# A change to a kernel

A Trainium2 kernel in raw Bass. Each change is traced through the code before it is run; then its result is given, and at the end why.

## The inputs

From the reference program:

~~~python
D_MODEL = 1024
BATCH = 1
SEQ = 512
DEPTH = 1
D_MIX = D_MODEL
D_LRU = D_MIX // 2
LRU_HEADS = 8
LRU_HEAD_DIM = D_LRU // LRU_HEADS
CONV_WIDTH = 4
LRU_C = 8.0
D_FOURIER = D_MIX - D_LRU
FOURIER_GROUPS = 4
FOURIER_GROUP_DIM = D_FOURIER // FOURIER_GROUPS
D_IN_PROJ = 2 * D_LRU + D_FOURIER
N_EXPERTS = 16
CAPACITY_FACTOR = 2
D_FF_EXPERT = 2 * D_MODEL
EPS = 1e-6
CHUNK = 64
LEFT_CHUNKS = 8
BAND_CHUNKS = LEFT_CHUNKS + 1
BAND = BAND_CHUNKS * CHUNK
N_HEADS = 8
HEAD_DIM = 64
ATTN_WIDTH = N_HEADS * HEAD_DIM
MAX_REL = 128
N_REL = CHUNK + MAX_REL
ATTN_SCALE = 1.0 / math.sqrt(HEAD_DIM)
NEG_INF = -1e30
SSM_WIDTH = 512
SSM_GROUP = 16
SSM_GROUPS = SSM_WIDTH // SSM_GROUP
SSM_STATE = 64
DT_MIN = 0.001
DT_MAX = 0.1
NORM_EPS = 1e-6
IN_COLS = 4 * ATTN_WIDTH + 2 * SSM_WIDTH + 2 * D_MODEL
SPLITS = list(np.cumsum([ATTN_WIDTH, ATTN_WIDTH, ATTN_WIDTH, ATTN_WIDTH, SSM_WIDTH, SSM_WIDTH, D_MODEL])[:])
_drawn_inputs = setup_inputs
def setup_inputs(seed=0):
    out = dict(first_inputs(seed))
    for name, value in second_inputs(seed + 1).items():
        if name != "x":
            out[name + "_2"] = value
    return out
def setup_inputs(seed=0):
    import zlib
    import numpy as np
    out = dict(_drawn_inputs(seed))
    spreads = {}
    factors = {'norm1_g': 3.136,
     'conv_b': 2.914,
     'lru_ba_f': 8.0,
     'lru_bx_f': 8.0,
     'lru_ba_b': 8.0,
     'lru_bx_b': 8.0,
     'norm2_g': 3.665,
     'normf_g': 2.712,
     'norm_gain_2': 8.0,
     'rel_bias_2': 8.0,
     'ssm_a_re_2': 64.0,
     'ssm_a_im_2': 64.0,
     'ssm_log_dt_2': 64.0,
     'ssm_b_re_2': 64.0,
     'ssm_b_im_2': 64.0,
     'ssm_c_re_2': 64.0,
     'ssm_c_im_2': 64.0,
     'b_glu_2': 53.947,
     'gate_bias_2': 40.359,
     'final_gain_2': 7.792}
    for name, (base, spread) in spreads.items():
        noise = np.random.default_rng([zlib.crc32(name.encode()), seed]).standard_normal(out[name].shape)
        drawn = base * np.exp(spread * noise) if base else spread * noise
        out[name] = __import__('jax').numpy.asarray(drawn.astype(out[name].dtype))
    for name, factor in factors.items():
        out[name] = (out[name] * factor).astype(out[name].dtype)
    return out
~~~

## The kernel

This version passes the check below. Parts that the changes do not touch are left out, as marked.

~~~python
from contextlib import ExitStack
import numpy as np
import concourse.bass as bass
from concourse import mybir
f32, f32r = mybir.dt.float32, mybir.dt.float32r
ALU = mybir.AluOpType
ACT = mybir.ActivationFunctionType
AX = mybir.AxisListType.X
P = 128
S = 512
D = 1024
TT = S // P
KT = D // P
LRU = D // 2
CT = LRU // P
CONV = 4
CONV_LEFT = CONV // 2
NE = 16
CAP = 2 * S // NE
# ... lines 20 to 29 left out
GRP, SG, NS = 32, 16, 64
T8 = P // SG
NCH = S // T8
# ... lines 33 to 41 left out
UNIT = 2048
RING = 12
RING2 = 3
B1_UNITS = 12
WIDE = 2 * UNIT
E_UNITS = 12
WIDE_RING = RING // 2
EARLY = 3
# ... lines 50 to 54 left out
TINY = -float(np.finfo(np.float32).tiny)
# ... lines 56 to 75 left out
        self.bank_full, self.unit_used = bank_full, unit_used
# ... lines 77 to 94 left out
def build(nc, x, cols_d, cst_d, wbd_d, w_in, dft_s, earlier_d, w_out, w_gate, w_up, w_down, gf_d, w_in2, relp,
          bc_d, w_glu, w_ao, w_so, w_out2, gfin_d, out, u_dram, y_dram, x_dram, l_dram):
    with ExitStack() as ctx:
        base = (nc.sbuf_base + 31) // 32 * 32
        ends = {}
        def area(name, off, *shape, parts=P, dtype=f32):
            n = int(np.prod(shape))
            assert off >= 0 and off + n <= SBUF, (name, off + n)
            ends[name] = off + -(-n // 8) * 8
            v = nc.alloc_sbuf_tensor_at(name, [P, n], dtype, offset=base + 4 * off)[0:parts, :]
            if len(shape) == 1:
                return v
            letters = "abcd"[:len(shape)]
            return v.rearrange(f"p ({' '.join(letters)}) -> p {' '.join(letters)}",
                               **dict(zip(letters[1:], shape[1:])))
        def area_r(name, off, *shape):
            return area(name, off, *shape, dtype=f32r)
        def flat(v):
            return v.rearrange("p a b -> p (a b)")
        ring = [area(f"ring{s}", s * UNIT, UNIT) for s in range(RING)]
        ring_r = [area_r(f"ring{s}_r", s * UNIT, UNIT) for s in range(RING)]
        wide = [area(f"wide{s}", s * WIDE, WIDE) for s in range(WIDE_RING)]
        xres = area("xres", RING * UNIT, TT, D)
        nrm = area("nrm", ends["xres"], TT, D)
        hT = area("hT", ends["nrm"], KT, S)
        hT_hi = area_r("hT_hi", ends["nrm"], KT, S)
        hT_lo = area_r("hT_lo", ends["xres"], KT, S)
        added, turned_rows = nrm, xres
        hT_lo2 = area_r("hT_lo2", RING * UNIT, KT, S)
        extra = area("extra", ends["xres"], WIDE)
# ... lines 125 to 135 stand in the diff
        def col(name, i=0, n=1):
            return cols[:, COL[name] + i:COL[name] + i + n]
        mixT = area("mixT", Z, 2 * CT, S)
# ... lines 139 to 156 stand in the diff
        mid_lo = area_r("mid_lo", ends["mid_hi"], CT, P)
        aff = area("aff", Z, TT, NE + 2)
        posT = area("posT", ends["aff"], TT, NE + 2)
        sel = area("sel", ends["posT"], TT, CAP)
        gsel = area("gsel", ends["sel"], TT, 2, CAP)
        gselT = area("gselT", ends["gsel"], TT, P)
# ... lines 163 to 167 left out
        eo = area("eo", ends["actT"], 512)
        counted = area("counted", ends["gsel"], S)
# ... lines 170 to 173 left out
        slot_x2 = area("slot_x2", 11 * UNIT, 512)
        chosenT = area_r("chosenT", ends["gsel"], S)
        slot_hi, slot_lo = (area_r(n, ends["th"] + i * 512, 512) for i, n in enumerate(("slot_hi", "slot_lo")))
        lent = area("lent", ends["xinT"], WIDE)
# ... lines 178 to 189 stand in the diff
        zaT = area("zaT", 3 * UNIT, CT, S)
        zsT = area("zsT", 11 * UNIT, CT, S)
        gaT = area("gaT", 6 * UNIT, KT, S)
        assert ends["gaT"] <= RING * UNIT
        hi_b2 = [ring_r[s] for s in B2_HI]
        att_a = area("att_a", ends["xres"], 10 * P)
        att_b = area("att_b", ends["att_a"], 6 * P)
        att_c = area("att_c", 8 * UNIT, 4 * P)
        pT_b = area("pT_b", ends["att_c"], 10 * P)
        assert ends["pT_b"] <= 9 * UNIT
# ... lines 200 to 216 left out
        hbd = area("hbd", ends["ybuf"], 2, CGP, 2, NCH)
        tmp = area("tmp", ends["hbd"], 2, 512)
        wext = area("wext", ends["tmp"], 2, CGP, P)
        wc = area("wc", ends["wext"], 2, CGP, (T8 + 1) * SG)
# ... lines 221 to 227 stand in the diff
        za_hi = area_r("za_hi", ends["pT"], CT, S)
        y_hi = area_r("y_hi", ends["za_hi"], CT, S)
        ga_hi = area_r("ga_hi", ends["pT"], KT, S)
        ys_hi = area_r("ys_hi", ends["bbd"], CT, S)
        za_lo, y_lo, ys_lo, ga_lo = (area_r(f"{n}_lo", ends[n] - w * S, w, S)
                                     for n, w in (("zaT", CT), ("qT", CT), ("kT", CT), ("gaT", KT)))
        assert ends["ga_hi"] <= ends["bbd"]
# ... lines 235 to 250 left out
        unit_used = sem("unit_used")
# ... lines 252 to 261 left out
        square_sum, root_mean, normed = sem("square_sum"), sem("root_mean"), sem("normed")
# ... lines 263 to 266 left out
        conv_ready, acts_ready, m2_ready, root_ready, lru_done = (
            sem("conv_ready"), sem("acts_ready"), sem("m2_ready"), sem("root_ready"), sem("lru_done"))
        gelu_in, gelu_tanh, gt_free = sem("gelu_in"), sem("gelu_tanh"), sem("gt_free")
        soft_in, soft_out, aff_ready, pos_ready = (
            sem("soft_in"), sem("soft_out"), sem("aff_ready"), sem("pos_ready"))
        earlier_in, sel_ready, gsel_ready, tanh_ready, act_ready = (
            sem("earlier_in"), sem("sel_ready"), sem("gsel_ready"), sem("tanh_ready"), sem("act_ready"))
# ... lines 274 to 392 left out
        def read(name, ins):
            ins.then_inc(bank_read[jobs.bank(name)], 1)
# ... lines 395 to 415 left out
        split_tiles = [f"{n}{k}" for n, w in (("xT", KT), ("four", 2), ("mix", CT), ("lru", CT), ("yT", KT), ("za", CT), ("y", CT),
                                              ("ys", CT), ("ga", KT)) for k in (Y_ORDER if n == "yT" else range(w))]
# ... lines 418 to 426 left out
        def high_stands(eng, tile):
            eng.wait_ge(hi_ready, split_tiles.index(tile) + 1)
        def both_stand(eng, tile):
            if tile in jobs.of:
                was_read(eng, tile)
            else:
                eng.wait_ge(lo_ready, in_sbuf.index(tile) + 1)
# ... lines 434 to 449 left out
        def _(sp):
            def load(unit, src, inner):
                s = slot_of(unit)
                if unit >= MOE_END:
# ... lines 454 to 456 left out
                    sp.wait_ge(unit_used, last + 1)
                    if v == SLOT8_BACK:
                        sp.wait_ge(*jobs.end(f"pv{PAIRS - 1}"))
                sp.dma_start(view(unit, inner), src).then_inc(ring_full[s], 16)
            for t in range(TT):
                sp.dma_start(xres[:, t, :], x[t * P:(t + 1) * P, :]).then_inc(x_in[t], 16)
            w_in_k = w_in.rearrange("(k p) n -> p k n", p=P)
            top_rows, rest_rows = slice(0, KT // 2), slice(KT // 2, KT)
            sp.dma_start(view(0, 256)[:, top_rows, :], w_in_k[:, top_rows, 0:256]).then_inc(ring_full[0], 16)
            sp.dma_start(view(0, 256)[:, rest_rows, :], w_in_k[:, rest_rows, 0:256]).then_inc(rest_in, 16)
# ... lines 467 to 471 left out
            sp.dma_start(ring[W_DFT][:, 0:NDFT], dft_s).then_inc(ring_full[W_DFT], 16)
            w_out_m = w_out.rearrange("(m p) n -> p m n", p=P)
            load(8, w_out_m[:, 4:6, :], D)
            sp.wait_ge(unit_used, 5)
            load(9, w_out_m[:, 6:8, :], D)
            load(10, w_out_m[:, 0:2, :], D)
            def load_halves(e, m, dst, arrived, i):
                if m < KT:
                    w, j = (w_gate, w_up)[m % 2], m // 2
                    src = w[bass.ds(e, 1), 2 * j * P:(2 * j + 2) * P, :].rearrange("a (p i) n -> p (a i n)", i=2)
                else:
                    j = m - KT
                    src = w_down[bass.ds(e, 1), 4 * j * P:(4 * j + 4) * P, :].rearrange("a (p i) n -> p (a i n)", i=4)
                sp.wait_ge(half_used[i], 1)
                sp.dma_start(dst[:, 0:UNIT], src[:, 0:UNIT]).then_inc(half_full[i], 16)
                sp.wait_ge(unit_used, B1_UNITS + i + 1)
                sp.dma_start(dst[:, UNIT:WIDE], src[:, UNIT:WIDE]).then_inc(arrived, 16)
            def load_expert(e, m, dst, arrived, parts=False):
                if m < KT:
                    w, j = (w_gate, w_up)[m % 2], m // 2
                    src = w[bass.ds(e, 1), 2 * j * P:(2 * j + 2) * P, :].rearrange("a (p i) n -> p (a i n)", i=2)
                else:
                    j = m - KT
                    src = w_down[bass.ds(e, 1), 4 * j * P:(4 * j + 4) * P, :].rearrange("a (p i) n -> p (a i n)", i=4)
                    if parts and j == 2:
                        sp.dma_start(dst[:, 0:2 * D], src[:, 0:2 * D]).then_inc(down_rows[2], 16)
                        dst, src = dst[:, 2 * D:], src[:, 2 * D:]
                    elif parts:
                        sp.dma_start(dst[:, 0:2 * D], src[:, 0:2 * D]).then_inc(down_rows[0], 16)
                        sp.dma_start(dst[:, 2 * D:3 * D], src[:, 2 * D:3 * D]).then_inc(down_rows[1], 16)
                        dst, src = dst[:, 3 * D:], src[:, 3 * D:]
                sp.dma_start(dst, src).then_inc(arrived, 16)
            def load_first(n):
                q = place(n)
                load_expert(0, n, moe_ring[q], moe_full[q])
            sp.wait_ge(unit_used, 7)
            load_first(0)
            sp.wait_ge(unit_used, 8)
# ... lines 510 to 516 stand in the diff
            load_first(3)
            load_first(4)
            sp.wait_ge(unit_used, 11)
            load_first(6)
# ... lines 521 to 531 stand in the diff
                    for m in range(E_UNITS):
                        n = (r + 1) * E_UNITS + m
                        q = place(n)
                        if first and q == MOE_RING + 1:
                            load_halves(r + 1, m, moe_ring[1], moe_full[1], 1)
                            continue
                        if first:
                            sp.wait_ge(unit_used, B1_UNITS + before_in_ring[q - MOE_RING] + 1)
                        else:
                            sp.wait_ge(unit_used, i * (TURN * E_UNITS) + (B1_UNITS + n - MOE_RING + 1))
# ... lines 542 to 549 left out
            for u, c in enumerate(order):
# ... lines 551 to 555 left out
                if u == RING2 - 1:
                    for t in range(TT):
                        sp.wait_ge(between, t + 1)
                        sp.dma_start(x_dram[t * P:(t + 1) * P, :], added[:, t, :]).then_inc(x_saved, 16)
            sp.wait_ge(x_saved, 16 * TT)
            sp.wait_ge(slot_x2_out, 16)
            sp.wait_ge(*jobs.end(f"pv{PAIRS - 1}"))
            sp.dma_start(added, x_dram.rearrange("(t p) n -> p t n", p=P)).then_inc(x_back, 16)
# ... lines 564 to 568 left out
            for o in range(2 * TT):
                t, h = o // 2, slice(o % 2 * 512, o % 2 * 512 + 512)
                sp.wait_ge(final_ready, o + 1)
                sp.dma_start(out[t * P:(t + 1) * P, h], added[:, t, h]).then_inc(stored, 16)
            sp.wait_ge(stored, 16 * 2 * TT)
        @block.tensor
        def _(pe):
# ... lines 576 to 655 left out
            def out_project(prefix, rows, unit0, ms, rows_ready, router=False):
                for u, m0 in enumerate(ms):
# ... lines 658 to 673 left out
                    if not tail:
                        last.then_inc(unit_used, 1)
# ... lines 676 to 756 left out
            def places():
                pe.wait_ge(pos_ready, 1)
# ... lines 759 to 781 left out
            def expert(e, turn, r, final=False):
# ... lines 783 to 832 left out
                if not final:
                    pe.wait_ge(sel_ready, e + 2)
# ... lines 835 to 842 left out
                pe.wait_ge(gsel_ready, e + 1)
# ... lines 844 to 850 left out
                for j in range(4):
                    parts, two = final and j == 3, final and j == 2
# ... lines 853 to 872 left out
                    last.then_inc(unit_used, 1)
# ... lines 874 to 906 left out
            pe.wait_ge(sel_ready, 1)
# ... lines 908 to 937 left out
            for u in range(2):
# ... lines 939 to 948 left out
                if u == 0:
                    last.then_inc(unit_used, 1)
# ... lines 951 to 1056 left out
        def _(act_e):
# ... lines 1058 to 1064 left out
            def deviations():
                act_e.wait_ge(eps_set, 1)
                act_e.activation(stat[:, 61:62], eps, ACT.Sqrt)
                for t in range(TT):
                    act_e.wait_ge(x_in[t], 16)
                    act_e.activation(nrm[:, t, :], xres[:, t, :], ACT.Square, scale=D ** -0.5,
                                     accum_out=stat[:, t:t + 1]).then_inc(square_sum, 1)
                    act_e.wait_ge(square_sum, t + 1)
                    act_e.activation(stat[:, 4 + t:5 + t], stat[:, t:t + 1], ACT.Sqrt, bias=eps).then_inc(deviation, 1)
            def scaled_hi(prefix, gain, order=range(KT)):
                for k in order:
                    full(act_e, f"{prefix}{k}")
                    tile_hi(hT_hi[:, k, :], bank[k][:, :], scale=col(gain, k))
            def copy_out(name, dst, src=None):
                full(act_e, name)
                read(name, act_e.activation(dst, bank[jobs.bank(name)][:, :] if src is None else src, ACT.Copy))
            def weights_hi(unit):
                loaded(act_e, unit)
                if unit == 9:
                    act_e.wait_ge(unit_used, 6)
# ... lines 1085 to 1091 stand in the diff
                    s = B2_HI[unit - M]
                    act_e.wait_ge(unit_used, last_of[s // 2] + 1)
                elif unit > M:
                    act_e.wait_ge(unit_used, unit - 1)
                act_e.activation(hi_of(unit), used(unit, ring[slot_of(unit)]), ACT.Copy).then_inc(w_hi, 1)
            def tile_hi(dst, src, **kw):
                act_e.activation(dst, src, ACT.Copy, **kw).then_inc(hi_ready, 1)
            deviations()
            loaded(act_e, 0)
            act_e.activation(hi_of(0)[:, 0:UNIT // 2], ring[0][:, 0:UNIT // 2], ACT.Copy).then_inc(w_hi, 1)
# ... lines 1102 to 1106 left out
            act_e.activation(kneg, kneg, ACT.Ln, bias=1.0).then_inc(lam_ln, 1)
            act_e.wait_ge(pad_zero, 1)
            def project_out(n):
                copy_out(f"in{n}", lrux[:, n, CONV_LEFT:CONV_LEFT + S] if n < CT else mixT[:, n if n < 8 else n - 8, :])
            def gates(c):
                if c == 0:
                    act_e.wait_ge(k_ready, 1)
                for d in range(2):
                    tile = gt[:, d, :, :]
                    if c:
                        act_e.wait_ge(gt_free, c)
                    for j in range(2):
# ... lines 1119 to 1125 stand in the diff
                                     bias=kpos[:, k:k + 1])
                    act_e.activation(tile[:, 3, :], tile[:, 0, :], ACT.Tanh, scale=kneg[:, k:k + 1],
                                     bias=kneg[:, k:k + 1]).then_inc(decay_ready, 1)
                    act_e.wait_ge(decay_ready, 2 * c + d + 1)
                    act_e.activation(tile[:, 0, :], tile[:, 2, :], ACT.Square).then_inc(acts_ready, 1)
            def roots_of(c):
                for d in range(2):
                    act_e.wait_ge(m2_ready, 2 * c + d + 1)
                    act_e.activation(gt[:, d, 3, :], gt[:, d, 3, :], ACT.Sqrt).then_inc(root_ready, 1)
# ... lines 1135 to 1139 left out
            def gelu_tanhs(c):
                act_e.wait_ge(gelu_in, c + 1)
                act_e.activation(lrux[:, c, 0:S], lrux[:, c, 0:S], ACT.Tanh, scale=GELU_C * GELU_A).then_inc(gelu_tanh, 1)
            def gate_out(c):
# ... lines 1144 to 1146 left out
                act_e.activation(lrux[:, c, 0:S], mixT[:, c, :], ACT.Square).then_inc(gate_squared, 1)
# ... lines 1148 to 1190 left out
            for c in range(CT):
                act_e.wait_ge(lru_done, c + 1)
                tile_hi(mix_hi[c], mixT[:, c, :])
            weights_hi(11)
            for t in range(TT):
                def turned_out(hs):
                    for h in hs:
                        name = f"xb{t}_{h}"
                        copy_out(name, xT[h][:, :, t * P:(t + 1) * P],
# ... lines 1200 to 1203 left out
                if t:
                    act_e.wait_ge(square_sum, TT + t)
                else:
                    act_e.wait_ge(lru_done, CT)
                act_e.activation(squares, xres[:, t, :], ACT.Square,
# ... lines 1209 to 1214 stand in the diff
            copy_out("scoreT", score, bank[jobs.bank("scoreT")][0:NE, :])
            half = CAP * 4
            for part in range(2):
                copy_out(f"rows{part}", first_rows[:, half * part:half * part + half],
                         bank[jobs.bank(f"rows{part}")][:, 0:half])
            full(act_e, "posT")
            read("posT", act_e.activation(posT[:, :, 0:NE], bank[jobs.bank("posT")][:, 0:TT * NE].rearrange("p (t e) -> p t e", t=TT),
                                          ACT.Copy))
            def expert(e, final=False):
# ... lines 1224 to 1238 left out
                act_e.wait_ge(unit_used, e * E_UNITS + (B1_UNITS + KT - 1))
                for b in range(2):
                    act_e.activation(th[:, b, :], bank[1 + b][:, :], ACT.Tanh, scale=0.5).then_inc(tanh_ready, 1)
# ... lines 1242 to 1250 left out
                if not final:
                    act_e.wait_ge(unit_used, e * E_UNITS + (B1_UNITS + E_UNITS))
                    act_e.activation(eo, bank[7][:, :], ACT.Copy).then_inc(bank_read[7], 1)
# ... lines 1254 to 1260 left out
            act_e.wait_ge(unit_used, last_of[B2_HI[0] // 2] + 1)
            act_e.activation(hi_of(M)[:, 0:UNIT // 2], ring[slot_of(M)][:, 0:UNIT // 2], ACT.Copy)
            act_e.wait_ge(slot_root, 1)
            act_e.activation(slot_hi, th[:, 0, :], ACT.Copy, scale=stat[:, 50:51]).then_inc(slot_high, 1)
            act_e.activation(hi_of(M)[:, UNIT // 2:UNIT], ring[slot_of(M)][:, UNIT // 2:UNIT], ACT.Copy).then_inc(w_hi, 1)
# ... lines 1266 to 1268 left out
            act_e.activation(prep[:, 0, :], col("log_dt", 0, GP), ACT.Exp).then_inc(prep_exp, 1)
            act_e.wait_ge(prep_in, 2)
            act_e.activation(prep[:, 3, :], prep[:, 1, :], ACT.Exp).then_inc(prep_exp, 1)
            act_e.activation(prep[:, 4, :], prep[:, 1, :], ACT.Exp, scale=float(T8)).then_inc(prep_exp, 1)
            act_e.wait_ge(sin_arg, 1)
            act_e.activation(prep[:, 7, :], prep[:, 5, :], ACT.Sin, scale=0.5).then_inc(prep_sin, 1)
# ... lines 1275 to 1295 left out
            for i in range(STEPS):
# ... lines 1297 to 1308 left out
                for n in range(2):
                    name, g = f"gate{2 * i + n}", 2 * i + n
                    full(act_e, name)
                    src = bank[jobs.bank(name)][:, :]
                    if g < 2 * CT:
                        dst = (zaT if g < CT else zsT)[:, g % CT, :]
                        if g == CT:
                            act_e.wait_ge(slot_x2_out, 16)
                        act_e.activation(dst, src, ACT.Tanh, scale=0.5).then_inc(th_ready, 1)
                    else:
                        j = g - 2 * CT
# ... lines 1320 to 1326 stand in the diff
                        for h in (i - 1, i):
                            name = f"probT{h}_{b}"
                            copy_out(name, pTs[h % 2][:, at:at + w], bank[jobs.bank(name)][:, 0:w])
                if i % 2 == 0 and 0 < i < HEADS:
                    state_rows(i // 2)
# ... lines 1332 to 1341 left out
                if i in (GELU_STEP, GELU_STEP + 1):
                    cs = range(2 * (i - GELU_STEP), 2 * (i - GELU_STEP) + 2)
                    for c in cs:
                        act_e.wait_ge(ygelu_in, c + 1)
                        act_e.activation(tmp[:, c % 2, :], tmp[:, c % 2, :], ACT.Tanh, scale=GELU_C).then_inc(ytanh, 1)
# ... lines 1347 to 1349 left out
            weights_hi(M + 21)
            weights_hi(M + 22)
            for n in range(CT):
                name = f"glu{n}"
                if n == 0:
# ... lines 1355 to 1361 stand in the diff
                tile_hi(ys_hi[:, c, :], ysT[:, c, :])
            for u in range(24, 27):
                weights_hi(M + u)
            for d in range(KT):
                act_e.wait_ge(merged, d + 1)
# ... lines 1367 to 1370 left out
            for o in range(2 * TT):
                was_read(act_e, f"fin{o}")
                h = slice(o % 2 * 512, o % 2 * 512 + 512)
                act_e.activation(turned_rows[:, o // 2, h], added[:, o // 2, h], ACT.Square, scale=D ** -0.5,
                                 accum_out=stat[:, 40 + o:41 + o]).then_inc(square_sum, 1)
                if o % 2:
                    t = o // 2
                    act_e.wait_ge(half_sum, t + 1)
                    act_e.wait_ge(square_sum, 2 * TT + o + 1)
                    act_e.activation(stat[:, 52 + t:53 + t], stat[:, 40 + o:41 + o], ACT.Sqrt,
                                     bias=stat[:, 48 + t:49 + t]).then_inc(deviation, 1)
        @block.gpsimd
        def _(pool):
# ... lines 1384 to 1388 left out
            def roots(n0, count0):
                for t in range(TT):
                    pool.wait_ge(square_sum, count0 + t + 1)
                    c = stat[:, n0 + t:n0 + t + 1]
                    link(pool.tensor_scalar(c, c, 1.0 / D, EPS, ALU.mult, ALU.add))
                    pool.tensor_tensor(stat[:, n0 + 4 + t:n0 + 5 + t], c, stat[:, 62:63], ALU.pow).then_inc(root_mean, 1)
            pool.memset(eps, EPS).then_inc(eps_set, 1)
            pool.memset(lrux, 0.0).then_inc(pad_zero, 1)
            link(pool.memset(stat[:, 62:63], -0.5))
            def swap(c):
                pool.wait_ge(conv_ready, c + 1)
                if c:
                    full(pool, f"lru{c - 1}_3")
                for a in range(2):
# ... lines 1403 to 1410 stand in the diff
            for t in range(TT):
                c, g = stat[:, 28 + t:29 + t], stat[:, 36 + t:37 + t]
                pool.wait_ge(x_sums, t + 1)
                link(pool.tensor_scalar(c, stat[:, 24 + t:25 + t], 1.0, EPS, ALU.mult, ALU.add))
# ... lines 1415 to 1433 left out
            pool.indirect_dma_start(x_dram.rearrange("t (a c) -> (t a) c", a=2),
                                    bass.IndirectOffsetOnAxis(ap=slot_row, axis=0), slot_x2, None).then_inc(slot_x2_out, 16)
# ... lines 1436 to 1492 left out
            for t in range(TT):
                c = stat[:, 48 + t:49 + t]
                pool.wait_ge(square_sum, 2 * TT + 2 * t + 1)
                pool.tensor_scalar(c, stat[:, 40 + 2 * t:41 + 2 * t], 1.0, EPS, ALU.mult, ALU.add).then_inc(half_sum, 1)
        @block.vector
        def _(dve):
# ... lines 1499 to 1516 left out
            def tile_lo(tile, dst, src, hi):
                high_stands(dve, tile)
                tt(dst, src, hi, ALU.subtract).then_inc(lo_ready, 1)
# ... lines 1520 to 1526 left out
            for t in range(TT):
                dve.wait_ge(deviation, t + 1)
                link(dve.reciprocal(stat[:, 4 + t:5 + t], stat[:, 4 + t:5 + t]))
                dve.tensor_scalar(nrm[:, t, :], xres[:, t, :], stat[:, 4 + t:5 + t], None, ALU.mult).then_inc(normed, 1)
            dve.wait_ge(cols_in, 16)
            link(dve.tensor_scalar(kneg, col("lam", 0, 2 * CT), -1.0, None, ALU.mult))
            tt(kneg, kneg, col("lam", 0, 2 * CT), ALU.max).then_inc(halves, 1)
            scaled_lo("xT", "g1", range(2), hT_lo)
            dve.wait_ge(rest_in, 16)
            dve.tensor_copy(hi_of(0)[:, UNIT // 2:UNIT], ring[0][:, UNIT // 2:UNIT]).then_inc(rest_high, 1)
            dve.wait_ge(rest_high, 1)
# ... lines 1538 to 1545 stand in the diff
            link(dve.tensor_scalar(kpos, col("lam", 0, 2 * CT), 0.0, None, ALU.min))
            link(tt(kpos, kpos, kneg, ALU.subtract))
            link(dve.tensor_scalar(kpos, kpos, LRU_C / 2, None, ALU.mult))
            dve.tensor_scalar(kneg, kpos, -1.0, None, ALU.mult).then_inc(k_ready, 1)
            def convolved(c):
                was_read(dve, f"in{c}")
                o = conv[:, c, :]
                link(dve.tensor_scalar(o, lrux[:, c, 0:S], col("conv_w", c), col("conv_b", c), ALU.mult, ALU.add))
                for k in range(1, CONV):
                    last = stt(o, lrux[:, c, k:k + S], col("conv_w", k * CT + c), o, ALU.mult, ALU.add)
# ... lines 1556 to 1558 left out
            def recurrence_inputs(c):
                for d in range(2):
                    dve.wait_ge(acts_ready, 2 * c + d + 1)
                    stt(gt[:, d, 3, :], gt[:, d, 0, :], 1.0, gt[:, d, 3, :], ALU.add, ALU.mult).then_inc(m2_ready, 1)
# ... lines 1563 to 1565 left out
            def recurrence_scans(c):
# ... lines 1567 to 1573 left out
                tt(conv[:, c, :], gt[:, 0, 0, :], gt[:, 1, 0, :], ALU.add).then_inc(gt_free, 1)
# ... lines 1575 to 1590 left out
            def gated_lru(c):
                dve.wait_ge(gelu_tanh, c + 1)
                link(stt(mixT[:, c, :], lrux[:, c, 0:S], 1.0, mixT[:, c, :], ALU.add, ALU.mult))
                stt(mixT[:, c, :], mixT[:, c, :], 0.5, conv[:, c, :], ALU.mult, ALU.mult).then_inc(lru_done, 1)
            def gelu_cubes():
                for c in range(CT):
                    dve.wait_ge(gate_squared, c + 1)
                    g = lrux[:, c, 0:S]
                    stt(g, g, 1.0 / GELU_A, mixT[:, c, :], ALU.add, ALU.mult).then_inc(gelu_in, 1)
# ... lines 1600 to 1685 left out
            def gated(e):
                return tt(gsel, sel.unsqueeze(2).to_broadcast([P, TT, 2, CAP]),
                          aff[:, :, bass.ds(e, 1)].unsqueeze(3).to_broadcast([P, TT, 2, CAP]), ALU.mult)
# ... lines 1689 to 1705 left out
            dve.wait_ge(earlier_in, 16)
            full(dve, "row0")
            for t in range(TT):
                last = dve.scalar_tensor_tensor(counted, bank[jobs.bank("row0")][:, :], aff[:, t, 0:1],
                                                earlier[:, (TT - 1 - t) * P:(TT - 1 - t) * P + S], ALU.subtract, ALU.is_gt,
                                                accum_out=stat[:, 24 + t:25 + t])
                if t < TT - 1:
                    link(last)
            read("row0", last)
            was_read(dve, "row0")
# ... lines 1716 to 1722 stand in the diff
            first_gathered(1)
            top_scores(range(1, CAP // 8))
# ... lines 1725 to 1730 stand in the diff
            def slot_products(e, factor=0.5):
                for b in range(2):
                    dve.wait_ge(tanh_ready, 2 * e + (b + 1))
                    stt(th[:, b, :], th[:, b, :], 1.0, bank[1 + b][:, :], ALU.add, ALU.mult).then_inc(bank_read[1 + b], 1)
                dve.wait_ge(unit_used, e * E_UNITS + (B1_UNITS + KT))
# ... lines 1736 to 1738 left out
            def expert(e, plain=False, first=False):
# ... lines 1740 to 1743 left out
                dve.wait_ge(sel_ready, e + 2)
                if plain:
                    dve.tensor_copy(gsel, sel.unsqueeze(2).to_broadcast([P, TT, 2, CAP])).then_inc(gsel_ready, 1)
                else:
                    gated(e + 1).then_inc(gsel_ready, 1)
                filled(0, 0)
                if not plain:
                    dve.wait_ge(gsel_ready, e + 2)
                    select(e + 2).then_inc(sel_ready, 1)
# ... lines 1753 to 1771 left out
            for t in range(TT):
                for b in SCATTER[2 * t:2 * t + 2]:
                    dve.wait_ge(bank_read[b], LAST * EU[b] + moe_uses[b])
                tt(turned_rows[:, t, :], added[:, t, :], gfb, ALU.mult).then_inc(gained, 1)
# ... lines 1776 to 1780 left out
            for t in range(TT):
                dve.wait_ge(x_root, t + 1)
                stt(added[:, t, :], added[:, t, :], stat[:, 28 + t:29 + t], gfb, ALU.mult, ALU.mult).then_inc(between, 1)
            dve.wait_ge(gsel_ready, NE)
# ... lines 1785 to 1789 left out
            tt(slot_row, bank[6][:, 1:2], col("half"), ALU.add).then_inc(bank_read[6], 1)
# ... lines 1791 to 1793 left out
            dve.wait_ge(unit_used, MOE_END)
# ... lines 1795 to 1968 left out
            def scores_out(p, a):
                h = 2 * p + a
                for q in range(TT):
                    b, at = SCORE_AT[a, q]
                    name, nk, dst = f"score{p}_{b}", (q + 1) * P, att_tile(a, q)
                    full(dve, name)
                    src = bank[jobs.bank(name)][:, at:at + nk]
# ... lines 1976 to 1986 left out
                    dve.tensor_reduce(top_of(a, q), dst, AX, ALU.max, negate=True).then_inc(max_ready, 1)
# ... lines 1988 to 1990 left out
            for i in range(STEPS):
# ... lines 1992 to 2008 left out
                for n in range(2):
                    g = 2 * i + n
                    if g < 2 * CT:
                        name = f"gate{g}"
                        dst = (zaT if g < CT else zsT)[:, g % CT, :]
# ... lines 2014 to 2046 left out
                read(name, dve.tensor_scalar(tmp[:, 0, :], bank[jobs.bank(name)][:, :], 0.5, col("b_glu", c),
                                             ALU.mult, ALU.add))
# ... lines 2049 to 2095 left out
def lay_out(i):
# ... lines 2097 to 2107 left out
    parts = {
        "g1": tiles(f["norm1_g"]), "g2": tiles(f["norm2_g"]), "gb2": tiles(f["norm_gain_2"][0]),
        "conv_w": tiles(f["conv_w"].reshape(-1)), "conv_b": tiles(f["conv_b"]),
        "bias_lru": np.concatenate([tiles(f[n]) for n in ("lru_ba_f", "lru_bx_f", "lru_ba_b", "lru_bx_b")], 1),
        "lam": np.concatenate([tiles(f["lru_lam_f"]), tiles(f["lru_lam_b"])], 1),
        "b_glu": tiles(f["b_glu_2"][0]), "gate_b": tiles(f["gate_bias_2"][0]),
# ... lines 2114 to 2137 left out
    earlier = np.where(np.arange(S + (TT - 1) * P) <= (TT - 1) * P + np.arange(P)[:, None], TINY, 0.0).astype(np.float32)
# ... lines 2139 to 2146 left out
def kernel(**inputs):
# ... lines 2148 to 2151 left out
    for name, a in lay_out(inputs).items():
        a = np.ascontiguousarray(a)
        arrays[f"in_{name}"] = a
        args.append(nc.dram_tensor(f"in_{name}", a.shape, mybir.dt.from_np(a.dtype), kind="ExternalInput").ap())
    args.append(nc.dram_tensor("out", (S, D), f32, kind="ExternalOutput").ap())
    args.append(nc.dram_tensor("u_scratch", (LRU, T8, NCH), f32, kind="Internal").ap())
    args.append(nc.dram_tensor("y_scratch", (LRU, T8, NCH), f32, kind="Internal").ap())
    args.append(nc.dram_tensor("x_scratch", (S, D), f32, kind="Internal").ap())
    args.append(nc.dram_tensor("l_scratch", (CT, P, (2 * T8 - 1) * SG), f32, kind="Internal").ap())
# ... lines 2161 to 2163 left out
~~~

## The check

Each version is built for the chip and then run in the instruction-level simulator with its race detector on. The run must end, and the outputs must be finite and agree with the reference within bounds. A version can fail by a data race, a semaphore race, a deadlock, NaN or inf, wrong values, a read of memory that it has not written, or a refusal by the build. The simulator fills memory that was never written with NaN and refuses most reads of bytes that still belong to an earlier tile.

## Change 1, to the kernel above

~~~diff
--- before.py
+++ after.py
@@ -125,11 +125,9 @@
         cols = area("cols", ends["hT"], NCOLS)
         cst = area("cst", ends["cols"], NCST)
         stat = area("stat", ends["cst"], 64)
-        hbias = area("hbias", ends["stat"], 4 * CT + 3 * KT)
-        kpos = area("kpos", ends["hbias"], 2 * CT)
-        kneg = area("kneg", ends["kpos"], 2 * CT)
+        hbias = area("hbias", ends["stat"], 3 * KT)
         eps = stat[:, 63:64]
-        slot_row = area("slot_row", ends["kneg"], 1, dtype=mybir.dt.uint32)
+        slot_row = area("slot_row", ends["hbias"], 1, dtype=mybir.dt.uint32)
         Z = ends["slot_row"]
         ident, dft, slotrow = cst[:, 0:P], cst[:, P:3 * P], cst[:, 3 * P:3 * P + CAP]
         group_of = cst[:, 3 * P + CAP:NCST]
@@ -139,18 +137,24 @@
         lrux = area("lrux", ends["mixT"], CT, S + CONV)
         conv = area("conv", ends["lrux"], CT, S)
         gt = area("gt", ends["conv"], 2, 4, S)
-        ring.append(area("ring12", ends["conv"], UNIT))
-        ring_r.append(area_r("ring12_r", ends["conv"], UNIT))
-        hi_b1 = [ring_r[9], ring_r[5], ring_r[11], area_r("hi_out", ends["conv"] + UNIT, UNIT)]
-        squares = area("squares", ends["lrux"], D)
-        earlier = area("earlier", ends["squares"], S + (TT - 1) * P)
-        assert ends["earlier"] <= ends["conv"]
+        xT = [area("xT_a", ends["mixT"], KT // 2, S), area("xT_b", ends["mixT"] + KT // 2 * S, KT // 2, S)]
+        ring.append(area("ring12", ends["xT_b"], UNIT))
+        ring_r.append(area_r("ring12_r", ends["xT_b"], UNIT))
+        last_early = area("early1", ends["ring12"], WIDE)
+        squares = area("squares", ends["early1"], D)
+        earlier = area("earlier", ends["early1"], S + (TT - 1) * P)
+        top = area("top", ends["earlier"], 8, parts=NE)
+        gfb = area("gfb", ends["early1"], D)
+        hi_b1 = [ring_r[9], ring_r[5], ring_r[11], area_r("hi_out", ends["nrm"] + CT * S, UNIT)]
         mix_hi = [hT_hi[:, g, :] for g in range(CT)] + [area_r(f"mix_hi{g}", 3 * UNIT + g * S, S) for g in range(CT)]
         mix_lo = area_r("mix_lo", Z, 2 * CT, S)
         hi_dft = area_r("hi_dft", ends["gt"], NDFT)
         fold = area("fold", ends["hi_dft"], CT, HALF)
         sin_part = area("sin_part", ends["hi_dft"], CT, HB)
         swapped = area("swapped", max(ends["fold"], ends["sin_part"]), S)
+        gate_bias = area("gate_bias", ends["swapped"], 4 * CT)
+        kpos = area("kpos", ends["gate_bias"], 2 * CT)
+        kneg = area("kneg", ends["kpos"], 2 * CT)
         four_hi = area_r("four_hi", 0, 2, 2, CT, P)
         four_lo = area_r("four_lo", ends["four_hi"], 2, 2, CT, P)
         mid_hi = area_r("mid_hi", ends["four_lo"], CT, P)
@@ -178,12 +182,10 @@
         assert ends["lent"] == ends["eo"]
         first_rows = area("first_rows", ends["gsel"], 512)
         early = [area(f"early{EARLY - 1}", ends["nrm"], WIDE)]
-        late = [area(f"early{i}", ends["eo"] + i * WIDE, WIDE) for i in range(EARLY - 1)]
-        early += late[::-1]
-        score = area("score", ends[f"early{EARLY - 2}"], S, parts=NE)
-        rank = area("rank", ends["score"], S, parts=NE)
-        top = area("top", ends["rank"], 8, parts=NE)
-        xT = [area("xT_a", ends["mixT"], KT // 2, S), area("xT_b", ends["gt"], KT // 2, S)]
+        early += [last_early, area("early0", ends["eo"], WIDE)]
+        assert ends["early0"] <= ends["ring12"]
+        score = area("score", ends["sel"], S, parts=NE)
+        rank = area("rank", ends["gsel"], S, parts=NE)
         qT = area("qT", 0 * UNIT, CT, S)
         kT = area("kT", 1 * UNIT, CT, S)
         v_s = area("v_s", 2 * UNIT, TT, LRU)
@@ -221,7 +223,6 @@
         st = area("st", ends["wc"], 2, CGP, P)
         toep = area("toep", ends["st"], CG, P)
         gsT = area("gsT", ends["tmp"], KT, S)
-        gfb = area("gfb", ends[f"early{EARLY - 2}"], D)
         prep = area("prep", ends["wext"], 24, GP)
         prot = area("prot", ends["prep"], 2, GP, NCH // 2)
         assert ends["gsT"] <= ends["toep"] and ends["prot"] <= ends["toep"]
@@ -510,7 +511,10 @@
             load_first(1)
             load_expert(0, EXTRA, extra, extra_full)
             sp.wait_ge(gt_free, CT)
+            high_stands(sp, f"lru{CT - 1}")
+            both_stand(sp, f"lru{CT - 1}")
             load(11, w_out_m[:, 2:4, :], D)
+            load_first(8)
             sp.wait_ge(unit_used, 9)
             load_first(2)
             sp.wait_ge(unit_used, 10)
@@ -521,11 +525,9 @@
             sp.wait_ge(unit_used, B1_UNITS)
             load_first(7)
             sp.wait_ge(*jobs.end("logitT"))
-            load_first(8)
+            load_first(9)
             sp.wait_ge(*jobs.end("logits"))
             load_expert(0, LENT, lent, lent_full)
-            sp.wait_ge(sel_ready, 1)
-            load_first(9)
             load_halves(0, E_UNITS - 1, moe_ring[0], moe_full[0], 0)
             def load_turn(i, first=False, final=False):
                 for r in range(TURN):
@@ -1085,7 +1087,7 @@
                 elif unit == 10:
                     act_e.wait_ge(unit_used, 8)
                 elif unit == 11:
-                    act_e.wait_ge(gt_free, CT)
+                    act_e.wait_ge(unit_used, 8)
                 elif unit in in_units[2:]:
                     act_e.wait_ge(unit_used, in_units[in_units.index(unit) - 2] + 1)
                 elif unit in (M, M + 1):
@@ -1119,7 +1121,7 @@
                         name = f"lru{c}_{2 * d + j}"
                         full(act_e, name)
                         read(name, act_e.activation(tile[:, j, :], bank[jobs.bank(name)][:, :], ACT.Tanh, scale=0.5,
-                                                    bias=hbias[:, (2 * d + j) * CT + c:(2 * d + j) * CT + c + 1]))
+                                                    bias=gate_bias[:, (2 * d + j) * CT + c:(2 * d + j) * CT + c + 1]))
                     was_read(act_e, f"lru{c}_{2 * d}")
                     k = CT * d + c
                     act_e.activation(tile[:, 2, :], tile[:, 0, :], ACT.Exp, scale=kpos[:, k:k + 1],
@@ -1209,6 +1211,8 @@
                                  accum_out=stat[:, 8 + t:9 + t]).then_inc(square_sum, 1)
                 if t < TT - 1:
                     turned_out((0, 1))
+            act_e.wait_ge(square_sum, 2 * TT)
+            act_e.dma_start(earlier, earlier_d).then_inc(earlier_in, 16)
             copy_out("logitT", logT, bank[jobs.bank("logitT")][:, 0:P])
             act_e.wait_ge(soft_in, 1)
             act_e.activation(aff[:, :, 0:NE], aff[:, :, 0:NE], ACT.Exp).then_inc(soft_out, 1)
@@ -1320,7 +1324,7 @@
                         dst = (gaT if j < KT else gsT)[:, j % KT, :]
                         if j == KT:
                             full(act_e, f"ssm{CT - 1}")
-                        read(name, act_e.activation(dst, src, ACT.Tanh, scale=0.5, bias=hbias[:, 24 + j:25 + j]))
+                        read(name, act_e.activation(dst, src, ACT.Tanh, scale=0.5, bias=hbias[:, KT + j:KT + 1 + j]))
                 if i % 2 == 1 and i < HEADS:
                     for b in range(3):
                         w, at = (4, 3, 3)[b] * P, (0, 4, 7)[b] * P
@@ -1355,7 +1359,7 @@
                     full(act_e, f"score{PAIRS - 1}_1")
                 full(act_e, name)
                 read(name, act_e.activation(ysT[:, n, :], bank[jobs.bank(name)][:, :], ACT.Tanh, scale=0.25,
-                                            bias=hbias[:, 16 + CT + n:17 + CT + n]))
+                                            bias=hbias[:, CT + n:CT + 1 + n]))
             weights_hi(M + 23)
             for c in range(CT):
                 act_e.wait_ge(glu_ready, c + 1)
@@ -1403,8 +1407,6 @@
                     pool.dma_start(swapped[64 - 64 * a:128 - 64 * a, :], conv[64 * a:64 * a + 64, c, :]).then_inc(swap_in, 16)
             for c in range(CT):
                 swap(c)
-            pool.wait_ge(lru_done, CT)
-            pool.dma_start(earlier, earlier_d).then_inc(earlier_in, 16)
             roots(8, TT)
             pool.wait_ge(unit_used, B1_UNITS + WIDE_RING + EARLY)
             pool.dma_start(gfb, gf_d.partition_broadcast(P)).then_inc(gf_in, 16)
@@ -1538,8 +1540,8 @@
             weights_lo(0)
             scaled_lo("xT", "g1", range(2, KT), hT_lo)
             weights_lo(1)
-            dve.tensor_scalar(hbias[:, 0:4 * CT], col("bias_lru", 0, 4 * CT), 0.5, None, ALU.mult)
-            dve.tensor_scalar(hbias[:, 4 * CT:4 * CT + 3 * KT], col("b_glu", 0, 3 * KT), 0.5, None, ALU.mult)
+            dve.tensor_scalar(gate_bias, col("bias_lru", 0, 4 * CT), 0.5, None, ALU.mult)
+            dve.tensor_scalar(hbias, col("b_glu", 0, 3 * KT), 0.5, None, ALU.mult)
             wr = col("w_router", 0, KT * 2 * NE).rearrange("p (k e) -> p k e", k=KT)
             tt(wr, wr, col("g2", 0, KT).unsqueeze(2).to_broadcast([P, KT, 2 * NE]), ALU.mult)
             dve.wait_ge(lam_ln, 1)
@@ -1716,7 +1718,6 @@
             tt(sel, stat[:, 24:28].unsqueeze(2).to_broadcast([P, TT, CAP]),
                slotrow.unsqueeze(1).to_broadcast([P, TT, CAP]), ALU.is_equal).then_inc(sel_ready, 1)
             dve.wait_ge(sel_ready, 1)
-            gated(0).then_inc(gsel_ready, 1)
             was_read(dve, "scoreT")
             top_scores(range(1))
             first_gathered(0)
@@ -1725,6 +1726,8 @@
             link(dve.tensor_scalar(score, score, -0.5, None, ALU.is_lt))
             link(dve.tensor_tensor_scan(rank, ones[0:NE, :].to_broadcast([NE, S]), score, 0.0, ALU.mult, ALU.add))
             tt(rank, rank, score, ALU.mult).then_inc(pos_ready, 1)
+            dve.wait_ge(pos_ready, 1)
+            gated(0).then_inc(gsel_ready, 1)
             was_read(dve, "posT")
             dve.wait_ge(gsel_ready, 1)
             select(1).then_inc(sel_ready, 1)
~~~

### Trace

1. Hunks in order.
- `hbias` shrinks from 40 to 24 words; `kpos` and `kneg` leave the block before `slot_row`, so `Z` falls by 32 words.
- `xT_b` moves from `gt` onto `conv`; `ring12`, `early1`, `squares`, `earlier`, `top`, `gfb` and `hi_out` move.
- `gate_bias`, `kpos`, `kneg` go behind `swapped`.
- `early0` stays at `ends["eo"]`, with a new assert; `score` goes to `ends["sel"]`, `rank` to `ends["gsel"]`.
- SP adds two waits on `lru3`; expert loads 8 and 9 start sooner.
- `weights_hi(11)` waits `unit_used` 8 instead of `gt_free`.
- The gate bias is now read from `gate_bias`; the GLU and merge biases are reindexed.
- ACT now issues the `earlier` DMA after `square_sum` 8; Pool's issue goes away.
- DVE writes `gate_bias`; `gated(0)` moves behind `pos_ready`.

2. Layout, words from `Z`: `mixT` 0–4096, `lrux` 4 × 516 to 6160, `conv` to 8208, `gt` to 12304. New: `xT_a` 4096–6144, `xT_b` 6144–8192, `ring12` 8192–10240, `early1` 10240–14336, `squares`/`gfb` 14336–15360, `earlier` 14336–15232, `top` 15232–15240. `aff` 72, `posT` to 144, `sel` to 400, `gsel` to 912, `gselT` to 1424. If `xinT` (8 × 64 = 512) follows directly, it ends at 1936, `lent` and `eo` at 6032, `early0` at 10128. The new assert needs at most 10240, and 112 words are spare. The lines placing `xinT` are left out, so this is a likely sum, not a proof.

3. Is `xT_b` written over live `conv`? ACT runs `act_e.wait_ge(lru_done, c + 1)` for c = 0 to 3 before any `turned_out`. The last `conv` reader is `gated_lru(3)`, which carries that increment. The swap DMA's reads of `conv` fed the gate matmuls, which precede it. The same wait protects `xT_a` over `lrux`.

4. Does loading unit 11 into `ring12` hit `conv` words 8192–8208 (the last 16 of row 3)? `gt_free` 4 alone would not cover the later read in `gated_lru(3)`. The new `high_stands(sp, "lru3")` needs ACT's `tile_hi(mix_hi[3], ...)`, issued after `lru_done` 4. That orders it. `gt` itself is dead at `gt_free` 4, whose add reads the last scan results.

5. `load_first(8)` fills `early1` right after. The list is `[early2, early1, early0]`, and the old reversed list put `early1` second too. It covers the end of `gt` and `hi_dft` from 12304, perhaps `fold`. In `split_tiles`, `mix` precedes `lru`, so the count reached at `lru3` includes every Fourier split, and those need the matmuls that read `hi_dft` to have ended. `both_stand` adds the low halves, which DVE issues in order.

6. Can the new SP waits close a cycle? Units 8, 9 and 10 have been issued already. `weights_hi(11)` stands behind all four `tile_hi` calls on ACT, so the high half does not need unit 11. The low half on DVE needs unit 11 only if `weights_lo(11)` precedes `tile_lo` for `lru3`; that order is in left-out lines. The helpers take any engine, and `lo_ready` counts `in_sbuf` tiles. No cycle shows in print.

7. `hi_out` is now `ends["nrm"]` + 2048, which is `hT` rows 4 to 7. `mix_hi` uses rows 0 to 3, so no overlap. The earlier reader is the input projection through `hT_hi`; `weights_hi(11)` waits `unit_used` 8. The next writer is `load_first(7)` into `early2`, also `hT`, after `unit_used` 12, when PE has finished unit 11.

8. `early0` runs 6032–10128 over `xT` and `ring12`. Its load now waits `jobs.end("logitT")` instead of `sel_ready`. `xT` serves the router product, and unit 11 is used up before it: PE matmuls complete in program order, as the Trainium skill's TensorE page states. `lent` still waits for `logits`.

9. `squares` may cover `fold`, `swapped` or the bias columns. ACT writes it after `lru_done` 4, when Fourier and gate products are over and its own `kpos`, `kneg` reads are covered: DVE waited for `acts_ready`, which ACT increments after them, before that increment. `gate_bias` and `kpos` are written early, outside `swapped`; ACT waits `k_ready`, incremented by DVE after them.

10. `earlier` over `squares`: four deviation increments plus four more give 8 = `2 * TT`, and ACT waits for it before `dma_start`. An ACT-issued plain DMA is legal. DVE still waits `earlier_in` 16, fed by one DMA. Removing Pool's issue removes its `lru_done` wait, but `roots(8, TT)` waits `square_sum` 5 to 8, which imply it.

11. `score` over `gsel`: its first writer is ACT's `scoreT` copy. The first `gsel` write, `gated(0)`, now follows `dve.wait_ge(pos_ready, 1)`, whose instruction is the last printed reader of `score`. Without the move, `gsel` would be destroyed; the move settles that.

12. `rank` shares 912–1424 with `first_rows`, `counted` and `gselT`. Is `first_rows` still read when `rank` is written? Both `first_gathered` calls precede the rank scan on DVE; their bodies are left out, but they likely wait for PE's transposes, which read `first_rows`. `counted` was finished before `read("row0", last)`. For `gselT`, PE passes `places` on `pos_ready`, then `gsel_ready`; its in-order transposes read `rank` before any `gselT` copy can follow.

13. Does delaying `gated(0)` deadlock? PE waits `sel_ready` 2 before `gsel_ready` 1 in `expert(0)`, and `select(1)` came after `posT` already. `gated(0)` now depends only on the rank, which itself precedes `posT`. No wait on `gsel_ready` 1 gains a new dependence.

14. `gfb` over `earlier` and `top`: Pool waits `unit_used` 12 + 6 + 3 = 21, nine units into expert 0. The ninth is a down unit behind `gsel_ready` 1, which follows `pos_ready` 1. Hence the DVE reads of `earlier` and `top` have ended.

15. Bias indices: old 16 + CT + n becomes CT + n, and 24 + j becomes KT + j, a shift of 16, equal to the removed 4·CT. The largest merge column is g = 23, inside 24.

16. Forecast: no printed line leaves a conflict open. The riskiest access is `load_first(8)` together with `ring12` over `conv` and `gt`, closed by `high_stands` and `both_stand` on `lru3`. The remaining doubt is the unseen DVE order for unit 11, the `xinT` placement, and hidden uses of moved areas. The version is expected to pass.

Verdict before the run: it passes the check (chance of passing: 77 in 100).

### Result

The version passed the check. It also gave the right result on a Trainium2 chip.

## Why change 1 passed

A near version failed with a data race:

~~~text
RaceCondition: Single-core race (core 0)
WRITE(xT_b_143) without proper synchronization with prior op READ(ring12_r_98) which is PE instruction #609, but this WRITE is only synchronized with PE instructions through #608.
Prior Instruction I-1411 :  PE Matmult out=[dt.float32@bank5_set:[[512, 128], [1, 512]]] in=[dt.float32r@ring12_r_98_set:[[2048, 128], [1, 512]], dt.float32r@hT_hi_82_set+1280:[[4096, 128], [1, 128]]] start_tensor_calc=False stop_tensor_calc=False tile_size=(128, 128) tile_position=(0, 0) 
[cut]
~~~

From that version to this one (the hunks that bear on the fault; 9 others are left out):

~~~diff
--- before.py
+++ after.py
@@ -140,9 +138,13 @@
         conv = area("conv", ends["lrux"], CT, S)
         gt = area("gt", ends["conv"], 2, 4, S)
-        last_slot = ends["conv"] - 48
-        ring.append(area("ring12", last_slot, UNIT))
-        ring_r.append(area_r("ring12_r", last_slot, UNIT))
+        xT = [area("xT_a", ends["mixT"], KT // 2, S), area("xT_b", ends["mixT"] + KT // 2 * S, KT // 2, S)]
+        ring.append(area("ring12", ends["xT_b"], UNIT))
+        ring_r.append(area_r("ring12_r", ends["xT_b"], UNIT))
+        last_early = area("early1", ends["ring12"], WIDE)
+        squares = area("squares", ends["early1"], D)
+        earlier = area("earlier", ends["early1"], S + (TT - 1) * P)
+        top = area("top", ends["earlier"], 8, parts=NE)
+        gfb = area("gfb", ends["early1"], D)
         hi_b1 = [ring_r[9], ring_r[5], ring_r[11], area_r("hi_out", ends["nrm"] + CT * S, UNIT)]
-        squares = area("squares", ends["lrux"], D)
         mix_hi = [hT_hi[:, g, :] for g in range(CT)] + [area_r(f"mix_hi{g}", 3 * UNIT + g * S, S) for g in range(CT)]
         mix_lo = area_r("mix_lo", Z, 2 * CT, S)
@@ -178,12 +183,8 @@
         first_rows = area("first_rows", ends["gsel"], 512)
         early = [area(f"early{EARLY - 1}", ends["nrm"], WIDE)]
-        late = [area("early0", ends["eo"], WIDE), area("early1", ends["ring12"], WIDE)]
+        early += [last_early, area("early0", ends["eo"], WIDE)]
         assert ends["early0"] <= ends["ring12"]
-        early += late[::-1]
-        earlier = area("earlier", ends["early1"], S + (TT - 1) * P)
-        top = area("top", ends["earlier"], 8, parts=NE)
         score = area("score", ends["sel"], S, parts=NE)
         rank = area("rank", ends["gsel"], S, parts=NE)
-        xT = [area("xT_a", ends["mixT"], KT // 2, S), area("xT_b", last_slot, KT // 2, S)]
         qT = area("qT", 0 * UNIT, CT, S)
         kT = area("kT", 1 * UNIT, CT, S)
~~~

The easiest break is ACT's transposed copies into `xT` starting while PE still multiplies with weight unit 11 in `ring12`. ACT's printed guards before those copies (`lru_done`, `weights_hi(11)`, and presumably `copy_out`'s `full` on the `xb` bank) do not name PE's last read of unit 11.

What keeps it right is placement. `xT_b` starts at `ends["mixT"] + KT // 2 * S`, words 6144–8192 from `Z`, and `area("ring12", ends["xT_b"], UNIT)` starts where it ends, 8192–10240. `xT_b` covers only dead words: `conv` and the last 16 of `lrux`, whose final printed uses precede `lru_done` 4.

The near version put both at `last_slot = ends["conv"] - 48`, each 2048 words from 8160: the same bytes. Its message names the pair: the write of `xT_b` is ordered only through PE #608, while #609 still reads `ring12_r`. Offset 1280 in `hT_hi` is 2 × 512 + 256, so `mix_hi` row 2, third token tile, matching `w_out_m[:, 2:4, :]`. Likely the write belongs to an earlier token tile's `xb` copy.

The rule, from code and message: a copy that nothing orders behind a reader's last matmul must not share its bytes. The kernel before the change kept them apart too: `ring12` at `ends["conv"]`, `xT_b` at `ends["gt"]`.

The trace in hindsight. The forecast was right. Step 2 decides it: its recounted ranges, `xT_b` 6144–8192 and `ring12` 8192–10240, are disjoint. No step states that ACT writes `xT_b` while PE may still read unit 11, so that risk was closed by the numbers alone; step 16 named `load_first(8)` as riskiest instead. One detail of step 1 is wrong: `xT_b` did not lie on `gt` before but at `ends["gt"]`, just behind it, where `hi_dft` starts; no later step rests on that. Step 3 passes over the 16 words of `lrux` row 3 (6144–6160) under `xT_b`; its `lru_done` wait covers them. Steps 2, 5, 6, 7 and 12 rested on left-out lines: where `xinT` stands, which slots `place` gives loads 7 and 8, DVE's order for unit 11, and the body of `first_gathered`. The clean run settles the build assert, the deadlock doubt and the absence of a detected race.

To carry over. When buffers are repacked, compare the byte ranges of a weight slot that PE still reads and a tile another engine fills in the same phase; where nothing orders that engine behind PE's last read, the ranges must be disjoint.
